# A change to a kernel

A Trainium2 kernel in raw Bass. Each change is traced through the code before it is run; then its result is given, and at the end why.

## The inputs

From the reference program:

~~~python
D_MODEL = 1024
BATCH = 1
SEQ = 512
DEPTH = 2
HEAD_DIM = 64
N_ATTN_HEADS = 8
ATTN_WIDTH = N_ATTN_HEADS * HEAD_DIM
DILATED_PATTERNS = ((128, 1), (512, 4), (2048, 16))
ROPE_THETA = 10000.0
NEG_INF = -1e30
N_DELTA_HEADS = 4
DELTA_DK = 128
DELTA_DV = 128
DELTA_K_WIDTH = N_DELTA_HEADS * DELTA_DK
DELTA_V_WIDTH = N_DELTA_HEADS * DELTA_DV
DELTA_CONV = 4
DELTA_CHUNK = 64
MIX_WIDTH = ATTN_WIDTH + DELTA_V_WIDTH
IN_COLS = 3 * ATTN_WIDTH + 2 * DELTA_K_WIDTH + 2 * DELTA_V_WIDTH + 2 * N_DELTA_HEADS
D_FF = 2816
FFN_CONV = 3
EPS = 1e-6
CHUNK = 64
POOL_WIDTH = D_MODEL // 2
POOL_WINDOWS = (2, 4, 8, 16)
N_POOL_GROUPS = len(POOL_WINDOWS)
POOL_GROUP = POOL_WIDTH // N_POOL_GROUPS
ATTN_WIDTH_2 = D_MODEL - POOL_WIDTH
N_HEADS = ATTN_WIDTH_2 // HEAD_DIM
ROPE_DIM = HEAD_DIM // 4
ROPE_THETA_2 = 500000.0
IDX_HEADS = 8
IDX_DIM = 64
IDX_ROPE_DIM = IDX_DIM // 4
TOPK_MAX = 256
Q_BLOCK = 64
D_FF_2 = 4 * D_MODEL
IN_WIDTH = sum(SPLITS)
def setup_inputs(seed=0):
    out = dict(first_inputs(seed))
    for name, value in second_inputs(seed + 1).items():
        if name != "x":
            out[name + "_2"] = value
    return out
def setup_inputs(seed=0):
    import zlib
    import numpy as np
    out = dict(_drawn_inputs(seed))
    spreads = {}
    factors = {'ffn_conv_b': 3.306,
     'g_pre_mix_2': 3.429,
     'pool_scale_2': 4.934,
     'g_post_mix_2': 4.716,
     'g_pre_ffn_2': 4.478,
     'g_post_ffn_2': 5.022}
    for name, (base, spread) in spreads.items():
        noise = np.random.default_rng([zlib.crc32(name.encode()), seed]).standard_normal(out[name].shape)
        drawn = base * np.exp(spread * noise) if base else spread * noise
        out[name] = __import__('jax').numpy.asarray(drawn.astype(out[name].dtype))
    for name, factor in factors.items():
        out[name] = (out[name] * factor).astype(out[name].dtype)
    return out
~~~

## The kernel

This version passes the check below. Parts that the changes do not touch are left out, as marked.

~~~python
from contextlib import ExitStack
import math
import numpy as np
import concourse.bass as bass
from concourse import mybir
F32 = mybir.dt.float32
F32R = mybir.dt.float32r
I32 = mybir.dt.int32
ALU = mybir.AluOpType
ACT = mybir.ActivationFunctionType
AX_X = mybir.AxisListType.X
P = 128
S = 512
D = 1024
KD = D // P
NT = S // P
LAYERS = 2
EPS = 1e-6
NEG = -1e30
REMOVED = -3e38
H1 = 8
HD = 64
HN = 4
CH = 64
NCH = S // CH
FF1 = 2816
NJ = FF1 // P
DCONV, FCONV = 4, 3
TOPK = 128
FF2 = 4096
NH2 = FF2 // P
HCH = 16
FCHUNKS = NH2 // HCH
U_IN = (28, 22)
POOL_U = 5
# ... lines 36 to 43 stand in the diff
SQ_NORM = ((0, 28), (0, 16))
SQ_OUT = ((20, 36), (8, 24))
ROOT, EXP, LOG, SILU = "sqrt_and_others", "exp_and_others", "natural_log", "silu_and_others"
SLOTS = 2 * 4 * NT + 3
# ... lines 48 to 59 left out
    second = []
# ... lines 61 to 66 left out
for _kind, _a, _k in ORDER:
# ... lines 68 to 76 left out
    return EVENT_OF["pre", t, k]
# ... lines 78 to 94 stand in the diff
         ("cos1", S), ("sin1", S), ("count", S), ("turn1", P), ("turn2", P),
         ("upto", P), ("even", 1), ("odd", 1), ("causal", P), ("level", 6 * P), ("icnt", 16)]
CAT, _o = {}, 0
for _n, _w in CONST:
# ... lines 99 to 106 left out
    at, o = {}, 0
    for n, w in table:
        at[n] = (o, w)
# ... lines 110 to 156 left out
        self.sem = ctx.enter_context(nc.semaphore(name))
        self.per, self.credit = per, credit
    def at(self, w, k):
        return self.credit + (LAYERS * self.per[0] if w.b else 0) + w.L * self.per[w.b] + k
class Where:
    def __init__(self, b, L):
        self.b, self.L = b, L
def build(nc, d):
    ctx = ExitStack()
    with ctx:
        def sb(name, shape, dt, c=ctx):
            return c.enter_context(nc.sbuf_tensor(name, shape, dt))
        def signal(name, first, second, credit=0):
            return Signal(ctx, nc, name, (first, second), credit)
# ... lines 171 to 176 left out
        hH = sb("hH", [P, KD, S], F32R)
        hL = sb("hL", [P, KD, S], F32R)
        raw = sb("raw", [P, 2, KD * P], F32)
        wH = sb("wH", [P, 2, KD * P], F32R)
        wL = sb("wL", [P, 2, KD * P], F32R)
        sq = sb("sq", [P, 2, S], F32)
        piece = sb("piece", [P, 2, S], F32)
# ... lines 184 to 214 left out
        with ExitStack() as share:
            mT2 = sb("mT2", [P, KD, S], F32, share)
            hidH2 = sb("hidH2", [P, HCH, S], F32R, share)
            hidL2 = sb("hidL2", [P, HCH, S], F32R, share)
# ... lines 219 to 231 stand in the diff
            pdL = sb("pdL", [P, 4, S], F32R, share)
# ... lines 233 to 235 left out
            pt2 = sb("pt2", [P, 2, S], F32, share)
# ... lines 237 to 242 stand in the diff
        DB = bank[0:3]
# ... lines 244 to 249 stand in the diff
        def prm(w, name, a, b):
            o = (PA2 if w.b else PA1)[name][0]
            return par[:, o + a:o + b]
        def prmd(w, name, i):
            return par[:, bass.ds(i + (PA2 if w.b else PA1)[name][0], 1)]
        loaded = [signal(f"loaded{s}", 16 * U1 // 2, 16 * U2 // 2) for s in range(2)]
        w_hi = signal("w_hi", U1, U2, 2)
        w_lo = signal("w_lo", U1, U2, 2)
        unit_done = signal("unit_done", U1, U2, 2)
        acc_free = [signal(f"acc_free{b}", GROUPS[0] // 2, (GROUPS[1] + 1 - b) // 2, 1) for b in range(2)]
        piece_ready = signal("piece_ready", *PIECES)
        piece_hi = signal("piece_hi", *PIECES)
        piece_lo = signal("piece_lo", *PIECES, 2)
# ... lines 263 to 283 left out
        turned = signal("turned", 12, 17)
# ... lines 285 to 291 stand in the diff
        pv_done = signal("pv_done", 32, 32)
        oa_read = signal("oa_read", 32, 32)
        tro_done = signal("tro_done", 16, 16)
# ... lines 295 to 317 left out
        glu_in = signal("glu_in", 2 * NJ, 0)
# ... lines 319 to 325 stand in the diff
        const_in = ctx.enter_context(nc.semaphore("const_in"))
        const_rest = ctx.enter_context(nc.semaphore("const_rest"))
# ... lines 328 to 332 left out
        def heads(ap):
# ... lines 334 to 344 left out
        def tile4(a, t):
# ... lines 346 to 352 stand in the diff
            o = P * (i * (i + 1) // 2)
            return bias2[:, o:o + P * (i + 1)]
        def att_step(n):
            return n // 2 % 4, n // 8, n % 2
        def att_place(w, i, dst):
            f0 = ATT[w.b][7]
            return dst[:, f0:f0 + 4, i * P:i * P + P]
# ... lines 360 to 373 left out
        DSTAT = bank[3:7]
# ... lines 375 to 385 left out
        def turn_of(b, u):
            if b == 0:
# ... lines 388 to 394 stand in the diff
        block = ctx.enter_context(nc.Block())
        @block.sync
        def _(sp):
            sp.dma_start(const[:, 0:CONST_FIRST], d["const"][:, 0:CONST_FIRST]).then_inc(const_in, 16)
# ... lines 399 to 405 stand in the diff
                sp.dma_start(x[:, 2 * q:2 * q + 2, :], d["x"][:, 2 * q:2 * q + 2, :]).then_inc(x_in[q], 16)
            sp.dma_start(const[:, CONST_FIRST:CONST_W], d["const"][:, CONST_FIRST:CONST_W]).then_inc(const_rest, 16)
# ... lines 408 to 419 stand in the diff
            sp.dma_start(d["out"], x[:, :, :]).then_inc(stored, 16)
            sp.wait_ge(stored, 16)
            for s in range(2):
                sp.wait_ge(loaded[s].sem, loaded[s].at(Where(1, LAYERS), 16))
            sp.wait_ge(par_loaded.sem, par_loaded.at(Where(1, LAYERS), 16))
        @block.gpsimd
        def _(pool):
            for ring in (w_lo, piece_lo):
                pool.nop().then_inc(ring.sem, ring.credit)
            def w_low(w, i2, s):
                pool.wait_ge(w_hi.sem, w_hi.at(w, 2 * i2 + s + 1))
                pool.wait_ge(unit_done.sem, unit_done.at(w, 2 * i2 + s - 1))
                pool.tensor_tensor(wL[:, s, :], raw[:, s, :], wH[:, s, :].bitcast(F32),
# ... lines 433 to 438 stand in the diff
            def layer_params(w):
                pool.wait_ge(par_in.sem, par_in.at(w, 1))
                pool.wait_ge(h_low.sem, h_low.at(w, KD))
                pool.dma_start(par_next[:, :], d["par"][w.L + (w.b * LAYERS + 1)]).then_inc(par_loaded.sem, 16)
# ... lines 443 to 455 left out
            for L in range(LAYERS):
# ... lines 457 to 486 left out
                with pool.Fori(0, 12) as i:
                    for s in range(2):
                        next_low(w, 40 + i, s)
            for L in range(LAYERS):
# ... lines 491 to 515 stand in the diff
                            next_low(w, 15 + 16 * c + i, s)
                            piece_low(w, N_HID2 + HCH * c + i * 2 + s, s, hidL2[:, bass.ds(i * 2 + s, 1), :],
                                      hidH2[:, bass.ds(i * 2 + s, 1), :])
# ... lines 519 to 522 left out
        def _(act):
            for ring in (w_hi, unit_done, *acc_free, sq_used, sc_read, turn_done, ix_used):
                act.nop().then_inc(ring.sem, ring.credit)
            def w_high(w, i2, s):
# ... lines 527 to 532 stand in the diff
                act.preload_act_table_set(name)
            def unit_wait(w, i2, s):
                act.wait_ge(unit_done.sem, unit_done.at(w, 2 * i2 + s + 1))
            def piece_high(w, n, s, dst, shape=lambda ap: ap):
                act.wait_ge(piece_ready.sem, piece_ready.at(w, n + 1))
                act.activation(dst, shape(piece[:, s, :]), ACT.Copy).then_inc(piece_hi.sem, 1)
            def square(w, r, s, src):
                act.wait_ge(sq_used.sem, sq_used.at(w, r - 1))
                act.activation(sq[:, s, :], src, ACT.Square).then_inc(sq_ready.sem, 1)
# ... lines 542 to 566 left out
            def turn_input(w, j, i2, s, bank_i, a2, scale):
                unit_wait(w, i2, s)
                act.wait_ge(turn_done.sem, turn_done.at(w, j - 1))
                act.activation(turn_src(w.b, j), ACC[bank_i][:, :], ACT.Copy,
                               scale=scale).then_inc(acc_free[bank_i].sem, 1)
# ... lines 572 to 581 stand in the diff
                    act.wait_ge(pt_done.sem, pt_done.at(w, m + 1))
                    if m >= 2:
# ... lines 584 to 592 stand in the diff
                act.activation(MT[w.b][:, k, :], ACC[bank_i][:, :], ACT.Copy)
                act.drain().then_inc(acc_free[bank_i].sem, 1)
# ... lines 595 to 613 left out
            for L in range(LAYERS):
# ... lines 615 to 720 left out
                for k in range(KD):
# ... lines 722 to 726 left out
                    if k < KD - 1:
                        next_high(w, 40 + y // 2, y % 2)
                output_root(w, 1)
                next_high(w, 51, 1)
# ... lines 731 to 760 stand in the diff
                for c in range(FCHUNKS):
# ... lines 762 to 768 stand in the diff
                                           ACT.Square).then_inc(piece_hi.sem, 1)
                            next_high(w, i + 15 + 16 * c, s)
                    for k in range(KD):
                        bk = (49 + k) % 2
                        next_high(w, k + 23 + 16 * c, 0)
                        unit_wait(w, k + 23 + 16 * c, 1)
# ... lines 775 to 781 stand in the diff
                output_root(w, 1)
                next_high(w, 46, 1)
        @block.vector
        def _(dve):
            def new_piece(w, n):
                dve.wait_ge(piece_lo.sem, piece_lo.at(w, n - 1))
            def low(w, half, k):
# ... lines 789 to 815 left out
            def sum_output(w, half, of_bank=None):
                r0 = SQ_OUT[w.b][half]
                for k in range(KD):
                    if of_bank:
                        of_bank(k)
                    if 1 <= k < KD - 1:
                        dve.wait_ge(sq_ready.sem, sq_ready.at(w, r0 + k + 1))
                        first = sq[:, 0, :] if k == 1 else SQ_SUM[w.b][:, :]
                        dve.tensor_tensor(SQ_SUM[w.b][:, :], first, sq[:, k % 2, :],
                                          ALU.add).then_inc(sq_used.sem, 2 if k == 1 else 1)
                        dve.drain()
                dve.drain().then_inc(sq_summed.sem, 1)
# ... lines 828 to 861 left out
            def attention(w, n):
                q, k, v, sc, pt, ao, st, _, n0 = ATT[w.b]
                if n < 32:
                    wd = P * (att_step(n)[1] + 1)
                    c = n % 4
                    dve.wait_ge(sc_done.sem, sc_done.at(w, n + 1))
                    if n >= 2:
# ... lines 869 to 889 stand in the diff
                    new_piece(w, n0 + f)
                    dve.tensor_copy(piece[:, f % 2, :], TRO[:, :]).then_inc(piece_ready.sem, 1)
            def convolve(w, c):
                u = c + 12
                dve.wait_ge(conv_in.sem, conv_in.at(w, c + 1))
                for lag in (1, 2, 3):
                    last = dve.scalar_tensor_tensor(xconv(c)[:, lag:S], ACC[u % 2][:, 0:S - lag],
# ... lines 897 to 937 left out
            def delta_pre(w, t, k):
                e = ev_pre(t, k)
                psum, free = heads(DB[e % 3][:, :]), d_free[e % 3].sem
                E, A, X, XT = (r[t % 2][:, :, :] for r in (eb, ab, xb, xtb))
# ... lines 942 to 1024 left out
            for L in range(LAYERS):
# ... lines 1026 to 1073 left out
                with dve.Fori(0, NJ // 2) as i:
                    for q in range(2):
                        for s in range(2):
# ... lines 1077 to 1081 left out
                            for lag in (1, 2):
                                last = dve.scalar_tensor_tensor(
# ... lines 1084 to 1092 left out
                        dve.tensor_tensor(piece[:, q, :], mT1[:, 2 * q, :], mT1[:, 2 * q + 1, :],
                                          ALU.mult).then_inc(piece_ready.sem, 1)
                sum_output(w, 1)
# ... lines 1096 to 1102 stand in the diff
                else:
                    dve.scalar_tensor_tensor(score, r, iw[:, i, h:h + 1], score, ALU.mult,
                                             ALU.add).then_inc(ix_used.sem, 1)
# ... lines 1106 to 1112 left out
            def top_round(rounds):
# ... lines 1114 to 1119 left out
                for i in [i for i, r in rounds if r == TOPK // 8 - 1]:
                    score = bias_of(1, i)
# ... lines 1122 to 1125 left out
            def gate_scale(w):
                dve.wait_ge(gates_done.sem, gates_done.at(w, 1))
# ... lines 1128 to 1133 stand in the diff
                unit_scaled(w, POOL_U + g, u, acc_free[(POOL_U + g) % 2].sem)
                dve.drain()
                src = u
                for step in range(g + 1):
                    lag, dst = 1 << step, sc2[:, step % 2, :]
# ... lines 1139 to 1141 left out
                    src = dst
# ... lines 1143 to 1148 left out
                dve.drain().then_inc(piece_ready.sem, 1)
            for L in range(LAYERS):
# ... lines 1151 to 1157 stand in the diff
                        gate_scale(w)
                    for y in IX_AT.get(u + 1, ()):
                        index_score(w, y)
# ... lines 1161 to 1182 stand in the diff
                    with dve.Fori(0, HCH // 2) as i:
                        for s in range(2):
                            bk = (33 + s) % 2
                            dve.wait_ge(unit_done.sem, unit_done.at(w, i * 2 + 30 + 32 * c + s + 1))
# ... lines 1187 to 1189 left out
                def add_chunk(k):
                    bk = (49 + k) % 2
# ... lines 1192 to 1196 left out
        def _(pe):
            pe.wait_ge(const_in, 16)
            ident = cst("ident")
            def unit(w, i2, s, bk, a2, tiles, rhs_hi, rhs_lo, first=True, last=True, pieces=None, w0=0, done=True,
                     between=(), whole=(0, 0)):
                pe.wait_ge(w_lo.sem, w_lo.at(w, 2 * i2 + s + 1))
                if first:
                    pe.wait_ge(acc_free[bk].sem, acc_free[bk].at(w, a2))
                for k in range(tiles):
                    if pieces is not None:
                        n = whole[1] if whole[0] <= k < whole[1] else k + 1
                        pe.wait_ge(piece_lo.sem, piece_lo.at(w, pieces + n))
                    c = (w0 + k) * P
                    for j, (wt, rhs) in enumerate(((wH, rhs_hi(k)), (wL, rhs_hi(k)), (wH, rhs_lo(k)))):
                        mm = pe.matmul(ACC[bk][:, :], wt[:, s, c:c + P], rhs, start=first and k == 0 and j == 0,
                                       stop=last and k == tiles - 1 and j == 2)
                    for n, small in enumerate(between):
                        if k == n + tiles - 1 - len(between):
                            small()
                if done is None:
                    return mm
                mm.then_inc(unit_done.sem, 1)
# ... lines 1219 to 1236 left out
            def first_pair(w, i2, banks, a2, half):
                r0 = SQ_NORM[w.b][half]
                for s in range(2):
                    pe.wait_ge(w_lo.sem, w_lo.at(w, 2 * i2 + s + 1))
                    pe.wait_ge(acc_free[banks[s]].sem, acc_free[banks[s]].at(w, a2[s]))
                for k in range(KD):
                    c = k * P
                    pe.wait_ge(h_high.sem, h_high.at(w, KD * half + k + 1))
                    for s in range(2):
                        for j, wt in enumerate((wH, wL)):
                            pe.matmul(ACC[banks[s]][:, :], wt[:, s, c:c + P], hH[:, k, :], start=k == 0 and j == 0,
                                      stop=False)
                    pe.wait_ge(sq_ready.sem, sq_ready.at(w, r0 + k + 1))
                    add_token_sums(STAT, sq[:, k % 2, :], k == 0, k == KD - 1).then_inc(sq_used.sem, 1)
                for s in range(2):
                    for k in range(KD):
                        if s == 0:
                            if k == KD // 2:
                                norm_scale(w, half)
                            pe.wait_ge(h_low.sem, h_low.at(w, KD * half + k + 1))
                        mm = pe.matmul(ACC[banks[s]][:, :], wH[:, s, k * P:k * P + P], hL[:, k, :], start=False,
                                       stop=k == KD - 1)
                    mm.then_inc(unit_done.sem, 1)
# ... lines 1260 to 1278 left out
            def index_logits(w, y):
# ... lines 1280 to 1284 left out
                p0 = h % 2 * HD
                pe.matmul((PT, OA)[y % 2][:, 0:P * (i + 1)], iqT[p0:p0 + HD, h // 2, i * P:i * P + P],
# ... lines 1287 to 1294 stand in the diff
                else:
                    for t in range(NT):
                        tr = pe.transpose(SC[j % 2][:, t * P:t * P + P], src[:, t * P:t * P + P], ident)
                    tr.then_inc(turned.sem, 1)
            def narrow(w):
                pe.wait_ge(gw_lo.sem, gw_lo.at(w, 1))
                for k in range(KD):
                    for j, (a, g) in enumerate(((hH, gwH), (hH, gwL), (hL, gwH))):
                        mm = pe.matmul(TRO[0:8, :], g[:, k * 8:k * 8 + 8], a[:, k, :],
                                       start=k == 0 and j == 0, stop=k == KD - 1 and j == 2)
                mm.then_inc(gates_raw.sem, 1)
            def narrow_turn(w):
                for t in range(NT):
                    tr = pe.transpose(OA[:, t * 8:t * 8 + 8], gates_place(w.b)[:, t * P:t * P + P], ident[0:8, 0:8])
                tr.then_inc(gates_done.sem, 1)
# ... lines 1310 to 1316 stand in the diff
                    if n_ == 0:
                        pe.wait_ge(turn_done.sem, turn_done.at(w, (12, 17)[w.b]))
                    if 1:
# ... lines 1320 to 1325 stand in the diff
                    pe.wait_ge(prob.sem, prob.at(w, m + 1))
                    if m:
                        pe.wait_ge(pt_copied.sem, pt_copied.at(w, m))
# ... lines 1329 to 1334 stand in the diff
                    pe.wait_ge(pt_copied.sem, pt_copied.at(w, m + 1))
                    if m:
                        pe.wait_ge(oa_read.sem, oa_read.at(w, m))
                    for j in range(i + 1):
                        mm = pe.matmul(OA[:, 0:HD], pt[:, m % 2, j * P:j * P + P],
# ... lines 1340 to 1368 left out
            def delta_pre(w, t, k):
# ... lines 1370 to 1377 left out
                LT, A, X, XT, M = (r[t % 2] for r in (eb, ab, xb, xtb, mb))
# ... lines 1379 to 1440 left out
            with pe.Fori(0, LAYERS) as L:
# ... lines 1442 to 1489 left out
                with pe.Fori(0, KD // 2) as i:
                    for m in range(2):
                        for u in range(3):
                            y = 3 * m + u
                            unit(w, i * 3 + 40 + y // 2, y % 2, m, i + 40, min(8, NJ - 8 * u),
                                 lambda k, u=u: hidH1[:, 8 * u + k, :], lambda k, u=u: hidL1[:, 8 * u + k, :],
                                 first=u == 0, last=u == 2, pieces=N_HID1 + 8 * u if m == 0 else None)
                output_sum(w, 1)
# ... lines 1498 to 1507 stand in the diff
                        turn(w, turn_of(1, u - 1))
                    if u == 0:
# ... lines 1510 to 1540 stand in the diff
                output_sum(w, 1)
# ... lines 1542 to 1555 left out
    w0, w1, par0, par1 = [], [], [], []
# ... lines 1557 to 1602 left out
~~~

## The check

Each version is built for the chip and then run in the instruction-level simulator with its race detector on. The run must end, and the outputs must be finite and agree with the reference within bounds. A version can fail by a data race, a semaphore race, a deadlock, NaN or inf, wrong values, a read of memory that it has not written, or a refusal by the build. The simulator fills memory that was never written with NaN and refuses most reads of bytes that still belong to an earlier tile.

## Change 1, to the kernel above

~~~diff
--- before.py
+++ after.py
@@ -36,8 +36,13 @@
 U1 = 28 + 8 + 2 * NJ + 3 * KD
 U2 = 22 + 8 + NH2 + 2 * KD * FCHUNKS
 UNITS = (U1, U2)
-G_IN = (28, 25)
-GROUPS = (28 + 8 + 2 * NJ + KD, 25 + 8 + NH2 + KD * FCHUNKS)
+GROUPS = (28 + 8 + 2 * NJ + KD, 21 + 16 + NH2 + KD * FCHUNKS)
+WPOOL, IN2, HALF_A, HALF_B, FF_2 = 11, 22, 22, 26, 30
+G_HALF, G_FF2 = 21, 37
+def tensor_of(p):
+    return p if p < WPOOL else IN2 - 1 if p == WPOOL else p - 1
+def group_of(b, u):
+    return u - (b == 1 and u > WPOOL)
 N_ATT1, N_DN1, N_HID1 = 0, 4, 8
 N_PD2, N_PY2, N_ATT2, N_HID2 = 0, 4, 8, 12
 PIECES = (8 + NJ, 12 + NH2)
@@ -78,17 +83,27 @@
 def ev_scan(c, j):
     return EVENT_OF["scan", c, j]
 IX_AT, _y = {}, 0
-for _u, _n in ((6, 3), (7, 6), (8, 6), (9, 6), (10, 6), (11, 5)):
+for _u, _n in ((6, 3), (7, 6), (8, 6), (9, 6), (10, 6), (12, 5)):
     IX_AT[_u] = tuple(range(_y, _y + _n))
     _y += _n
 assert _y == 32
-TOP_AT, _r = {}, 0
-for _u, _n in ((9, 1), (10, 1), (11, 1), (12, 1), (13, 1), (14, 2), (15, 2), (16, 2), (17, 2), (18, 2), (19, 1)):
-    TOP_AT[_u] = [[(1, r), (2, r)] for r in range(_r, _r + _n)]
+TOP_AT, TOP_STEPS, _r, _r3 = {}, {}, 0, 0
+for _u in range(10, IN2):
+    _n, _n3 = 1 + (_u >= 18), int(_u >= 12)
+    TOP_AT[_u] = [[(1, r), (2, r)] + [(3, q) for q in range(_r3, _r3 + _n3)][r - _r:r - _r + 1]
+                  for r in range(_r, _r + _n)]
     _r += _n
+    _r3 += _n3
 assert _r == TOPK // 8
-TOP_AT[20] = [[(3, 0)]]
-TOP_STEPS = {(r - 1) * 22 // 15 + 1: [(3, r)] for r in range(1, TOPK // 8)}
+for _i, _q in enumerate(range(_r3, TOPK // 8)):
+    TOP_STEPS[2 * _i + 1] = [(3, _q)]
+FILL, _f = [], 0
+for _n in range(SLOTS):
+    _k = min(4 * KD - _f, (2, 1)[_n % 2] if _n < 16 else (1, 0)[_n % 2])
+    FILL.append(tuple(range(_f, _f + _k)))
+    _f += _k
+assert _f == 4 * KD
+HALVES_AT = {n: [i // 4 for i in steps if i % 4 == 3] for n, steps in enumerate(FILL)}
 TWO_PI = (6.28125, 0.0019350051879882812, 2 * math.pi - 6.28125 - 0.0019350051879882812)
 PI_BELOW = 3.1415925
 CONST = [("ident", P), ("ones", P), ("invf", 1), ("eps", 1), ("one", 1), ("qscale", 1), ("halfpi", 1),
@@ -219,13 +234,14 @@
             relu = sb("relu", [P, 2, S], F32, share)
             sq_sum2 = sb("sq_sum2", [P, S], F32, share)
         with ExitStack() as share:
+            sb("hold_mT2", [P, KD, S], F32, share)
             qT2 = sb("qT2", [P, 4, S], F32, share)
             kT2 = sb("kT2", [P, 4, S], F32, share)
             v2 = sb("v2", [P, NT, S], F32, share)
             iqT = sb("iqT", [P, 4, S], F32, share)
             ikT = sb("ikT", [P, S], F32, share)
             bias2 = sb("bias2", [P, 10 * P], F32, share)
-            ir = sb("ir", [P, 2, S], F32, share)
+            ir = sb("ir", [P, 4, S], F32, share)
             pu = sb("pu", [P, 2, S], F32, share)
             turn2 = sb("turn2_in", [P, 2, S], F32, share)
             pdH = sb("pdH", [P, 4, S], F32R, share)
@@ -237,6 +253,8 @@
             ao2 = sb("ao2", [P, 2, P], F32, share)
             st2 = sb("st2", [P, 17], F32, share)
             rope_r2 = sb("rope_r2", [P, 2, S], F32, share)
+            pwH = sb("pwH", [P, S], F32R, share)
+            pwL = sb("pwL", [P, S], F32R, share)
         bank = [ctx.enter_context(nc.psum_tensor(f"bank{i}", [P, S], F32)) for i in range(8)]
         ACC = bank[0:2]
         STAT = bank[2]
@@ -244,6 +262,7 @@
         SC = bank[3:5]
         PT, OA, TRO = bank[5:8]
         OSUM, R1, WARM = bank[5], bank[6], bank[4]
+        MIX = (bank[2], bank[7])
         def cst(name, a=0, b=None):
             o, n = CAT[name]
             return const[:, o + a:o + (n if b is None else b)]
@@ -285,7 +304,7 @@
         turn_done = signal("turn_done", 12, 17, 2)
         sc_done = signal("sc_done", 32, 32)
         sc_read = signal("sc_read", 32, 32, 2)
-        nmax = signal("nmax", 32, 32)
+        nmin = signal("nmin", 32, 32)
         prob = signal("prob", 32, 32)
         pt_done = signal("pt_done", 32, 32)
         pt_copied = signal("pt_copied", 32, 32)
@@ -319,7 +338,9 @@
         gelu_done = signal("gelu_done", NJ, 0)
         ix_done = signal("ix_done", 0, 32)
         ix_relu = signal("ix_relu", 0, 32)
-        ix_used = signal("ix_used", 0, 32, 2)
+        ix_used = signal("ix_used", 0, 32, 4)
+        half_done = signal("half_done", 0, 8)
+        rsum = signal("rsum", 32, 32)
         pool_done = signal("pool_done", 0, 4)
         cos_done = signal("cos_done", 0, 13)
         rope_scaled = signal("rope_scaled", 0, 1)
@@ -346,7 +367,7 @@
             return gv[:, a + 4 * t:a + 4 * t + 4]
         ao1 = rstd[:, 0:2 * P].rearrange("p (m c) -> p m c", c=P)
         ATT = ((qT1, kT1, v1, sc1, pt1, ao1, st1, 0, N_ATT1), (qT2, kT2, v2, sc2, pt2, ao2, st2, 4, N_ATT2))
-        MX, NMX, SUM, RS = 0, 4, 8, 12
+        MN, SUM, RS = 0, 4, 8
         def bias_of(b, i):
             if b == 0:
                 return cst("count", S - P * (i + 1), S)
@@ -388,7 +409,15 @@
                 return u if u < 12 else None
             if u < POOL_U:
                 return u
-            return u - 4 if POOL_U + 4 <= u < 21 else None
+            return None if u < POOL_U + 4 or u == WPOOL else u - 4 - (u > WPOOL)
+        def unit_of_turn(b, j):
+            return j if b == 0 or j < POOL_U else j + 4 + (j + 4 >= WPOOL)
+        def acc_of(w, u):
+            g = group_of(w.b, u)
+            return g % 2, g // 2
+        def half_at(h, second):
+            g = G_HALF + KD * second + h
+            return g % 2, g // 2
         N_ROT = (8, 13)
         MT = (mT1, mT2)
         SQ_SUM = (rstd, sq_sum2)
@@ -399,7 +428,8 @@
             def load(w, src, i2, s):
                 sp.wait_ge(w_hi.sem, w_hi.at(w, 2 * i2 + s - 1))
                 sp.wait_ge(w_lo.sem, w_lo.at(w, 2 * i2 + s - 1))
-                sp.dma_start(raw[:, s, :], src).then_inc(loaded[s].sem, 16)
+                dst = raw[:, s, :] if len(src.shape) == 2 else raw[:, s, :].rearrange("p (u c) -> p u c", u=2)
+                sp.dma_start(dst, src).then_inc(loaded[s].sem, 16)
             for s in range(2):
                 load(Where(0, 0), d["w0"][s], 0, s)
             for q in range(4):
@@ -408,12 +438,23 @@
             with sp.Fori(1, U1 // 2) as i:
                 for s in range(2):
                     load(Where(0, 0), d["w0"][i * 2 + s], i, s)
-            for b in range(2):
-                with sp.Fori(1 - b, LAYERS) as L:
-                    w = Where(b, L)
-                    with sp.Fori(0, UNITS[b] // 2) as i:
-                        for s in range(2):
-                            load(w, d[f"w{b}"][L * UNITS[b] + i * 2 + s], i, s)
+            with sp.Fori(1, LAYERS) as L:
+                with sp.Fori(0, U1 // 2) as i:
+                    for s in range(2):
+                        load(Where(0, L), d["w0"][L * U1 + i * 2 + s], i, s)
+            with sp.Fori(0, LAYERS) as L:
+                w = Where(1, L)
+                for p in range(FF_2):
+                    if p < IN2:
+                        src = d["w1"][L * U2 + tensor_of(p)]
+                    else:
+                        second, j = divmod(p - HALF_A, 4)
+                        src = d["w1"][bass.ds(L * U2 + IN2 + 2 * j, 2), :, 512 * second:512 * second + 512]
+                        src = src.rearrange("u p c -> p u c")
+                    load(w, src, p // 2, p % 2)
+                with sp.Fori(FF_2 // 2, U2 // 2) as i:
+                    for s in range(2):
+                        load(w, d["w1"][L * U2 + i * 2 + s], i, s)
             for s in range(2):
                 load(Where(1, LAYERS), d["w1"][s], 0, s)
             sp.wait_ge(x_ready.sem, x_ready.at(Where(1, LAYERS), 0))
@@ -433,6 +474,13 @@
                                    ALU.subtract).then_inc(w_lo.sem, 1)
             def next_low(w, i2, s):
                 w_low(w, i2 + 1, s)
+            def low_of(w, p):
+                if w.b and p == WPOOL:
+                    pool.wait_ge(w_hi.sem, w_hi.at(w, p + 1))
+                    pool.tensor_tensor(pwL[:, :], raw[:, p % 2, 0:S], pwH[:, :].bitcast(F32),
+                                       ALU.subtract).then_inc(w_lo.sem, 1)
+                else:
+                    w_low(w, p // 2, p % 2)
             def piece_low(w, n, s, dst, hi, shape=lambda ap: ap):
                 pool.wait_ge(piece_hi.sem, piece_hi.at(w, n + 1))
                 pool.tensor_tensor(dst, shape(piece[:, s, :]), hi.bitcast(F32), ALU.subtract).then_inc(piece_lo.sem, 1)
@@ -491,25 +539,30 @@
                 w = Where(1, L)
                 layer_params(w)
                 pool.wait_ge(rope_scaled.sem, rope_scaled.at(w, 1))
-                for u in range(21):
-                    next_low(w, u // 2, u % 2)
+                for u in range(IN2):
+                    low_of(w, u + 2)
                     j = turn_of(1, u)
                     if j is not None and j < N_ROT[1]:
-                        pool.wait_ge(acc_free[u % 2].sem, acc_free[u % 2].at(w, u // 2 + 1))
+                        bk, a = acc_of(w, u)
+                        pool.wait_ge(acc_free[bk].sem, acc_free[bk].at(w, a + 1))
                         pool.wait_ge(turn_done.sem, turn_done.at(w, j - 1))
                         pool.tensor_tensor(pt2[:, j % 2, :], turn_src(1, j), rope_r(1)[0],
                                            ALU.mult).then_inc(cos_done.sem, 1)
                     if 0 < u - POOL_U <= 4:
                         g = u - POOL_U - 1
                         piece_low(w, N_PD2 + g, g % 2, pdL[:, g, :], pdH[:, g, :])
-                for g in range(4):
-                    piece_low(w, N_PY2 + g, g % 2, hL[:, g, :], hH[:, g, :])
-                next_low(w, 10, 1)
-                for f in range(4):
-                    piece_low(w, N_ATT2 + f, f % 2, att_place(w, f, hL), att_place(w, f, hH), heads)
-                with pool.Fori(0, 4) as i:
-                    for s in range(2):
-                        next_low(w, 11 + i, s)
+                    if u in (WPOOL + 1, WPOOL + 2):
+                        for g in (0, 1) if u == WPOOL + 1 else (2, 3):
+                            piece_low(w, N_PY2 + g, g % 2, hL[:, g, :], hH[:, g, :])
+                for n in range(SLOTS):
+                    for h in HALVES_AT[n]:
+                        if h % 2:
+                            low_of(w, HALF_A + h // 2 + 2)
+                    if n % 8 == 2 and n >= 10:
+                        f = (n - 10) // 8
+                        piece_low(w, N_ATT2 + f, f % 2, att_place(w, f, hL), att_place(w, f, hH), heads)
+                for p in range(HALF_B, FF_2):
+                    low_of(w, p + 2)
                 for c in range(FCHUNKS):
                     with pool.Fori(0, HCH // 2) as i:
                         for s in range(2):
@@ -527,6 +580,12 @@
                 act.wait_ge(loaded[s].sem, loaded[s].at(w, 16 * (i2 + 1)))
                 act.wait_ge(unit_done.sem, unit_done.at(w, 2 * i2 + s - 1))
                 act.activation(wH[:, s, :], raw[:, s, :], ACT.Copy).then_inc(w_hi.sem, 1)
+            def high_of(w, p):
+                if w.b and p == WPOOL:
+                    act.wait_ge(loaded[p % 2].sem, loaded[p % 2].at(w, 16 * (p // 2 + 1)))
+                    act.activation(pwH[:, :], raw[:, p % 2, 0:S], ACT.Copy).then_inc(w_hi.sem, 1)
+                else:
+                    w_high(w, p // 2, p % 2)
             def next_high(w, i2, s):
                 w_high(w, i2 + 1, s)
             def use_table(name):
@@ -572,10 +631,10 @@
             def attention(w, n):
                 q, k, v, sc, pt, ao, st, _, _ = ATT[w.b]
                 if n < 32:
-                    act.wait_ge(nmax.sem, nmax.at(w, n + 1))
+                    act.wait_ge(nmin.sem, nmin.at(w, n + 1))
                     wd = P * (att_step(n)[1] + 1)
                     act.activation(sc[:, n % 2, 0:wd], sc[:, n % 2, 0:wd], ACT.Exp,
-                                   bias=st[:, NMX + n % 4:NMX + n % 4 + 1],
+                                   bias=st[:, MN + n % 4:MN + n % 4 + 1], scale=-1.0,
                                    accum_out=st[:, SUM + n % 4:SUM + n % 4 + 1]).then_inc(prob.sem, 1)
                 m = n - 1
                 if 0 <= m < 32:
@@ -584,9 +643,27 @@
                         act.wait_ge(pv_done.sem, pv_done.at(w, m - 1))
                     wd = P * (att_step(m)[1] + 1)
                     act.activation(pt[:, m % 2, 0:wd], PT[:, 0:wd], ACT.Copy).then_inc(pt_copied.sem, 1)
+                m = n - 2
+                if 0 <= m < 32:
+                    c, p = m % 4, m // 2
+                    act.wait_ge(pv_done.sem, pv_done.at(w, m + 1))
+                    act.wait_ge(rsum.sem, rsum.at(w, m + 1))
+                    if p >= 2:
+                        act.wait_ge(tro_done.sem, tro_done.at(w, p - 1))
+                    act.activation(ao[:, p % 2, m % 2 * HD:m % 2 * HD + HD], OA[:, 0:HD], ACT.Copy,
+                                   scale=st[:, RS + c:RS + c + 1]).then_inc(oa_read.sem, 1)
                 if n % 8 == 2 and n >= 10:
                     f = (n - 10) // 8
                     piece_high(w, ATT[w.b][8] + f, f % 2, att_place(w, f, hH), heads)
+            def first_half(w, h):
+                p, (bk, a) = HALF_A + h // 2, half_at(h, 0)
+                if h % 2:
+                    act.wait_ge(unit_done.sem, unit_done.at(w, p + 1))
+                else:
+                    act.wait_ge(half_done.sem, half_done.at(w, h // 2 + 1))
+                act.activation(mT2[:, h, :], ACC[bk][:, :], ACT.Copy).then_inc(acc_free[bk].sem, 1)
+                if h % 2:
+                    high_of(w, p + 2)
             def out_unit(w, k, s, j2, half, bank_i):
                 unit_wait(w, j2, s)
                 square(w, SQ_OUT[w.b][half] + k, k % 2, ACC[bank_i][:, :])
@@ -731,30 +808,34 @@
             for L in range(LAYERS):
                 w = Where(1, L)
                 norm(w, 0)
-                for u in range(21):
+                for u in range(IN2):
                     for y in IX_AT.get(u, ()):
                         wd = P * (y // 8 + 1)
                         act.wait_ge(ix_done.sem, ix_done.at(w, y + 1))
-                        act.wait_ge(ix_used.sem, ix_used.at(w, y - 1))
-                        act.activation(ir[:, y % 2, 0:wd], (PT, OA)[y % 2][:, 0:wd], ACT.Relu,
+                        act.wait_ge(ix_used.sem, ix_used.at(w, y - 3))
+                        act.activation(ir[:, y % 4, 0:wd], (PT, OA)[y % 2][:, 0:wd], ACT.Relu,
                                        scale=HD ** -0.5).then_inc(ix_relu.sem, 1)
                     j = turn_of(1, u)
                     if j is not None:
-                        turn_input(w, j, u // 2, u % 2, u % 2, u // 2, HD ** -0.5 if 5 <= j < 9 else 1.0)
-                    next_high(w, u // 2, u % 2)
+                        turn_input(w, j, u // 2, u % 2, *acc_of(w, u), HD ** -0.5 if 5 <= j < 9 else 1.0)
+                    high_of(w, u + 2)
                     if 0 < u - POOL_U <= 4:
                         g = u - POOL_U - 1
                         piece_high(w, N_PD2 + g, g % 2, pdH[:, g, :])
-                for g in range(4):
-                    piece_high(w, N_PY2 + g, g % 2, hH[:, g, :])
-                next_high(w, 10, 1)
+                    if u in (WPOOL + 1, WPOOL + 2):
+                        for g in (0, 1) if u == WPOOL + 1 else (2, 3):
+                            piece_high(w, N_PY2 + g, g % 2, hH[:, g, :])
                 for n in range(SLOTS):
+                    for h in HALVES_AT[n - 1] if n else ():
+                        first_half(w, h)
                     attention(w, n)
                 use_table(ROOT)
-                for k in range(KD):
-                    out_unit(w, k, k % 2, 11 + k // 2, 0, (25 + k) % 2)
-                    if k < KD - 1:
-                        next_high(w, 11 + k // 2, k % 2)
+                for h in range(KD):
+                    bk, a = half_at(h, 1)
+                    act.wait_ge(acc_free[bk].sem, acc_free[bk].at(w, a + 1))
+                    square(w, SQ_OUT[1][0] + h, h % 2, mT2[:, h, :])
+                    if h % 2 and h < KD - 1:
+                        high_of(w, HALF_B + h // 2 + 2)
                 output_root(w, 0)
                 next_high(w, 14, 1)
                 norm(w, 1)
@@ -762,7 +843,7 @@
                     with act.Fori(0, HCH // 2) as i:
                         for s in range(2):
                             bk, n = (33 + s) % 2, N_HID2 + HCH * c + s
-                            act.wait_ge(acc_free[bk].sem, acc_free[bk].at(w, i + 12 * c + 16 + s + 1))
+                            act.wait_ge(acc_free[bk].sem, acc_free[bk].at(w, i + 12 * c + 18 + s + 1))
                             act.wait_ge(piece_lo.sem, piece_lo.at(w, i * 2 + n - 1))
                             act.activation(piece[:, s, :], relu[:, s, :], ACT.Square).then_inc(piece_ready.sem, 1)
                             act.activation(hidH2[:, bass.ds(i * 2 + s, 1), :], relu[:, s, :],
@@ -775,7 +856,7 @@
                         if c == 0:
                             act.activation(mT2[:, k, :], ACC[bk][:, :], ACT.Copy).then_inc(acc_free[bk].sem, 1)
                         else:
-                            act.wait_ge(acc_free[bk].sem, acc_free[bk].at(w, k // 2 + 12 * c + 24 + k % 2 + 1))
+                            act.wait_ge(acc_free[bk].sem, acc_free[bk].at(w, k // 2 + 12 * c + 26 + k % 2 + 1))
                             square(w, SQ_OUT[1][1] + k, k % 2, mT2[:, k, :])
                         if c == 0 or k < KD - 1:
                             next_high(w, k + 23 + 16 * c, 1)
@@ -869,21 +950,14 @@
                         dve.wait_ge(pt_done.sem, pt_done.at(w, n - 1))
                     dve.memset(st[:, 16:17], 0.0)
                     dve.tensor_tensor_reduce(sc[:, n % 2, 0:wd], SC[n % 2][:, 0:wd], bias_of(w.b, att_step(n)[1]),
-                                             1.0, NEG, ALU.add, ALU.max,
-                                             st[:, MX + c:MX + c + 1]).then_inc(sc_read.sem, 1)
-                    dve.drain()
-                    dve.tensor_scalar(st[:, NMX + c:NMX + c + 1], st[:, MX + c:MX + c + 1], -1.0, None,
-                                      ALU.mult).then_inc(nmax.sem, 1)
-                m = n - 2
+                                             -1.0, -REMOVED, ALU.add, ALU.min,
+                                             st[:, MN + c:MN + c + 1]).then_inc(sc_read.sem, 1)
+                    dve.drain().then_inc(nmin.sem, 1)
+                m = n - 1
                 if 0 <= m < 32:
-                    c, p = m % 4, m // 2
-                    dve.wait_ge(pv_done.sem, pv_done.at(w, m + 1))
-                    dve.reciprocal(st[:, RS + c:RS + c + 1], st[:, SUM + c:SUM + c + 1])
-                    dve.drain()
-                    if p >= 2:
-                        dve.wait_ge(tro_done.sem, tro_done.at(w, p - 1))
-                    dve.tensor_scalar(ao[:, p % 2, m % 2 * HD:m % 2 * HD + HD], OA[:, 0:HD],
-                                      st[:, RS + c:RS + c + 1], None, ALU.mult).then_inc(oa_read.sem, 1)
+                    c = m % 4
+                    dve.wait_ge(prob.sem, prob.at(w, m + 1))
+                    dve.reciprocal(st[:, RS + c:RS + c + 1], st[:, SUM + c:SUM + c + 1]).then_inc(rsum.sem, 1)
                 if n % 8 == 2 and n >= 10:
                     f = (n - 10) // 8
                     dve.wait_ge(tro_done.sem, tro_done.at(w, 4 * f + 4))
@@ -1096,7 +1170,7 @@
                 residual(w, 1, "postff", layer_after(w))
             def index_score(w, y):
                 i, h = y // 8, y % 8
-                score, r = bias_of(1, i), ir[:, y % 2, 0:P * (i + 1)]
+                score, r = bias_of(1, i), ir[:, y % 4, 0:P * (i + 1)]
                 dve.wait_ge(ix_relu.sem, ix_relu.at(w, y + 1))
                 if h == 0:
                     dve.tensor_scalar(score, r, iw[:, i, 0:1], None, ALU.mult).then_inc(ix_used.sem, 1)
@@ -1128,6 +1202,18 @@
                 dve.tensor_scalar(iw[:, :, :], OA[:, 0:32].rearrange("p (t h) -> p t h", h=8),
                                   8 ** -0.5, None, ALU.mult)
                 dve.drain()
+            def pool_scaled(w, g):
+                dve.wait_ge(pool_done.sem, pool_done.at(w, g + 1))
+                new_piece(w, N_PY2 + g)
+                dve.tensor_scalar(piece[:, g % 2, :], MIX[g % 2][:, :], prm(w, "pscale", g, g + 1), None,
+                                  ALU.mult).then_inc(piece_ready.sem, 1)
+            def add_half(w, h):
+                p, (bk, a) = HALF_B + h // 2, half_at(h, 1)
+                if h % 2:
+                    dve.wait_ge(unit_done.sem, unit_done.at(w, p + 1))
+                else:
+                    dve.wait_ge(half_done.sem, half_done.at(w, 4 + h // 2 + 1))
+                dve.tensor_tensor(mT2[:, h, :], mT2[:, h, :], ACC[bk][:, :], ALU.add).then_inc(acc_free[bk].sem, 1)
             def pool_window(w, g):
                 win = 2 << g
                 u = pu[:, g % 2, :]
@@ -1151,7 +1237,7 @@
                 w = Where(1, L)
                 dve.wait_ge(rope_ready, 1)
                 norm_scales(w)
-                for u in range(21):
+                for u in range(IN2):
                     if u == 0:
                         copy_gates(w)
                     if u == 2:
@@ -1161,22 +1247,18 @@
                     j = turn_of(1, u)
                     if j is not None:
                         turn_finish(w, j)
-                    else:
+                    elif u != WPOOL:
                         pool_window(w, u - POOL_U)
+                    if u in (WPOOL, WPOOL + 1):
+                        for g in (0, 1) if u == WPOOL else (2, 3):
+                            pool_scaled(w, g)
                     for rounds in TOP_AT.get(u, ()):
                         top_round(rounds)
-                for g in range(4):
-                    a = 21 + g
-                    dve.wait_ge(pool_done.sem, pool_done.at(w, g + 1))
-                    new_piece(w, N_PY2 + g)
-                    dve.tensor_scalar(piece[:, g % 2, :], ACC[a % 2][:, :], prm(w, "pscale", g, g + 1), None,
-                                      ALU.mult).then_inc(acc_free[a % 2].sem, 1)
-                    dve.drain().then_inc(piece_ready.sem, 1)
                 for n in range(SLOTS):
                     attention(w, n)
                     if n in TOP_STEPS:
                         top_round(TOP_STEPS[n])
-                sum_output(w, 0)
+                sum_output(w, 0, lambda h: add_half(w, h))
                 residual(w, 0, "post", (w, 1))
                 dve.wait_ge(rstd_ready.sem, rstd_ready.at(w, 2))
                 for c in range(FCHUNKS):
@@ -1287,8 +1369,8 @@
                           ikT[p0:p0 + HD, 0:P * (i + 1)], start=True, stop=True).then_inc(ix_done.sem, 1)
             def turn(w, j):
                 src = turn_src(w.b, j)
-                u = j if w.b == 0 or j < POOL_U else j + 4
-                pe.wait_ge(acc_free[u % 2].sem, acc_free[u % 2].at(w, u // 2 + 1))
+                bk, a = acc_of(w, unit_of_turn(w.b, j))
+                pe.wait_ge(acc_free[bk].sem, acc_free[bk].at(w, a + 1))
                 if j < N_ROT[w.b]:
                     pe.matmul(SC[j % 2][:, :], cst("turn2" if w.b else "turn1"), src, start=True,
                               stop=True).then_inc(turned.sem, 1)
@@ -1310,7 +1392,32 @@
             def keep_warm(free, n):
                 for _ in range(n):
                     pe.matmul(free[:, 0:P], cst("ones"), ident, start=True, stop=True)
-            def attention(w, n):
+            def pool_mix(w, g):
+                if g == 0:
+                    pe.wait_ge(w_lo.sem, w_lo.at(w, WPOOL + 1))
+                pe.wait_ge(piece_lo.sem, piece_lo.at(w, N_PD2 + g + 1))
+                if g >= 2:
+                    pe.wait_ge(piece_ready.sem, piece_ready.at(w, N_PY2 + g - 1))
+                c = g * P
+                pe.matmul(MIX[g % 2][:, :], pwH[:, c:c + P], pdH[:, g, :], start=True, stop=False)
+                pe.matmul(MIX[g % 2][:, :], pwL[:, c:c + P], pdH[:, g, :], start=False, stop=False)
+                pe.matmul(MIX[g % 2][:, :], pwH[:, c:c + P], pdL[:, g, :], start=False,
+                          stop=True).then_inc(pool_done.sem, 1)
+            def half_step(w, h, k, second):
+                p, (bk, a) = (HALF_B if second else HALF_A) + h // 2, half_at(h, second)
+                if k == 0:
+                    if h % 2 == 0:
+                        pe.wait_ge(w_lo.sem, w_lo.at(w, p + 1))
+                    pe.wait_ge(acc_free[bk].sem, acc_free[bk].at(w, a))
+                    if h == 0:
+                        pe.wait_ge(piece_lo.sem, piece_lo.at(w, (N_ATT2 if second else N_PY2) + 4))
+                c, kk = h % 2 * 512 + k * P, k + 4 * second
+                pe.matmul(ACC[bk][:, :], wH[:, p % 2, c:c + P], hH[:, kk, :], start=k == 0, stop=False)
+                pe.matmul(ACC[bk][:, :], wL[:, p % 2, c:c + P], hH[:, kk, :], start=False, stop=False)
+                mm = pe.matmul(ACC[bk][:, :], wH[:, p % 2, c:c + P], hL[:, kk, :], start=False, stop=k == 3)
+                if k == 3:
+                    mm.then_inc(unit_done.sem if h % 2 else half_done.sem, 1)
+            def attention(w, n, fill=()):
                 q, k, v, sc, pt, ao, st, _, n0 = ATT[w.b]
                 for n_ in (n,) if n < 32 else ():
                     f, i, h = att_step(n_)
@@ -1320,6 +1427,8 @@
                         pe.wait_ge(sc_read.sem, sc_read.at(w, n - 1))
                     pe.matmul(SC[n_ % 2][:, 0:P * (i + 1)], q[h * HD:h * HD + HD, f, i * P:i * P + P],
                               k[h * HD:h * HD + HD, f, 0:P * (i + 1)], start=True, stop=True).then_inc(sc_done.sem, 1)
+                for i in fill[0:1]:
+                    half_step(w, i // 4, i % 4, 0)
                 m = n - 1
                 if 0 <= m < 32:
                     f, i, h = att_step(m)
@@ -1329,6 +1438,8 @@
                     for j in range(i + 1):
                         tr = pe.transpose(PT[:, j * P:j * P + P], sc[:, m % 2, j * P:j * P + P], ident)
                     tr.then_inc(pt_done.sem, 1)
+                for i in fill[1:2]:
+                    half_step(w, i // 4, i % 4, 0)
                 m = n - 2
                 if 0 <= m < 32:
                     f, i, h = att_step(m)
@@ -1498,10 +1609,17 @@
             with pe.Fori(0, LAYERS) as L:
                 w = Where(1, L)
                 first_pair(w, 0, (0, 1), (0, 0), 0)
-                for u in range(21):
-                    if u > 1:
-                        unit(w, u // 2, u % 2, u % 2, u // 2, KD, h_hi, h_lo,
+                for u in range(IN2):
+                    if u == WPOOL:
+                        for g in (0, 1):
+                            pool_mix(w, g)
+                        pe.nop().then_inc(unit_done.sem, 1)
+                    elif u > 1:
+                        unit(w, u // 2, u % 2, *acc_of(w, u), KD, h_hi, h_lo,
                              between=[lambda y=y: index_logits(w, y) for y in IX_AT.get(u, ())])
+                    if u == WPOOL + 1:
+                        for g in (2, 3):
+                            pool_mix(w, g)
                     if u == 2:
                         pe.wait_ge(gates_copied.sem, gates_copied.at(w, 1))
                     if u and turn_of(1, u - 1) is not None:
@@ -1510,31 +1628,24 @@
                         narrow(w)
                     if u == 2:
                         narrow_turn(w)
-                turn(w, turn_of(1, 20))
-                for g in range(4):
-                    a = 21 + g
-                    mm = unit(w, 10, 1, a % 2, a // 2, 1, lambda k, g=g: pdH[:, g, :], lambda k, g=g: pdL[:, g, :],
-                              pieces=N_PD2 + g, w0=g, done=None)
-                    mm.then_inc(pool_done.sem, 1)
-                pe.wait_ge(pool_done.sem, pool_done.at(w, 4))
-                pe.nop().then_inc(unit_done.sem, 1)
+                turn(w, turn_of(1, IN2 - 1))
                 for n in range(SLOTS):
-                    attention(w, n)
-                    keep_warm(STAT, 3)
-                with pe.Fori(0, KD // 2) as i:
-                    for s in range(2):
-                        unit(w, i + 11, s, (25 + s) % 2, i + 12 + s, KD, h_hi, h_lo, pieces=(N_PY2, None)[s],
-                             whole=(4, 8))
+                    attention(w, n, FILL[n])
+                    if n < 16:
+                        keep_warm(STAT, 1)
+                for h in range(KD):
+                    for k in range(4):
+                        half_step(w, h, k, 1)
                 output_sum(w, 0)
-                first_pair(w, 15, (1, 0), (16, 17), 1)
+                first_pair(w, 15, (1, 0), (18, 19), 1)
                 for c in range(FCHUNKS):
                     with pe.Fori(1 - c, HCH // 2) as i:
                         for s in range(2):
-                            unit(w, i + 15 + 16 * c, s, (33 + s) % 2, i + 12 * c + 16 + s, KD, h_hi, h_lo)
+                            unit(w, i + 15 + 16 * c, s, (33 + s) % 2, i + 12 * c + 18 + s, KD, h_hi, h_lo)
                     with pe.Fori(0, KD // 2) as i:
                         for m in range(2):
                             for s in range(2):
-                                unit(w, i * 2 + 23 + 16 * c + m, s, (49 + m) % 2, i + 12 * c + 24 + m, KD,
+                                unit(w, i * 2 + 23 + 16 * c + m, s, (49 + m) % 2, i + 12 * c + 26 + m, KD,
                                      lambda k, s=s: hidH2[:, 8 * s + k, :], lambda k, s=s: hidL2[:, 8 * s + k, :],
                                      first=s == 0, last=s == 1,
                                      pieces=N_HID2 + HCH * c + 8 * s if m == 0 else None)
~~~

### Trace

1. The diff, hunk by hunk.
- Constants: GROUPS[1] becomes 21+16+32+16 = 85. WPOOL=11, IN2=22, and the half units sit at positions 22..29. IX_AT, TOP_AT, TOP_STEPS, FILL and HALVES_AT change.
- SBUF: `hold_mT2`, four-slot `ir`, `pwH` and `pwL` are added. PSUM: `MIX = (bank[2], bank[7])`.
- Signals: `nmin`, `half_done` and `rsum` are added, and `ix_used` gets credit 4. Among the new helpers are `unit_of_turn`, `acc_of` and `half_at`.
- SP: the pool weight is loaded at position 11, and two-tensor half loads go into `raw`.
- Pool: `low_of`; the PY2 pieces move to u=12,13; the lows of half positions 24..27 move into the attention slots.
- ACT: `high_of`; exp with scale -1; the scaled `OA` copy; `first_half`; PY2 highs at u=12,13.
- DVE: the min reduction, the reciprocal with `rsum`, `pool_scaled` at u=11,12, and `add_half`.
- PE: `pool_mix` at u=11,12, `half_step`, fills, and new group numbers.

2. Group counts. Units 0..21 without 11 give groups 0..20. Halves give 21..36. `first_pair(w, 15, (1, 0), (18, 19), 1)` takes groups 37 and 38: 37 is bank 1, a=18, and 38 is bank 0, a=19. The hidden units of c=0 run 37..52, outputs start at 53 (bank 1, 26), c=1 starts at 61 (30 = 12+18), and its outputs start at 77 (38 = 26+12). The end is 85, so bank 0 has 43 and bank 1 has 42, as `(GROUPS[1] + 1 - b) // 2` gives. These agree.

3. Loads. Positions 0..10 take tensors 0..10, 11 takes 21, and 12..21 take 11..20. Half position 22 takes tensors 22,23, columns 0..511, as [P,2,512]; position 26 takes the same pair, columns 512..1023. `half_step` reads column `h % 2 * 512 + k * P`, which matches. `raw` slot reuse waits for `w_hi` and `w_lo` at p-1, so tensor p-2 has been split. `pwH` and `pwL` are written at position 11 before `pool_mix` waits `w_lo` at 12. The preceding layer's readers ended long before, since ACT has by then waited on later `unit_done` counts.

4. `mT2` is now written during attention. It is the first tensor of its own stack, and `hold_mT2` is the first of the other, so the range is kept free. The full space sum cannot be formed from the printed lines.

5. Softmax change. The stored score is -(s+bias), reduced by min from 3e38, so MN = -max. Exp with scale -1 and bias MN gives exp(s - max). `rsum` is incremented on the reciprocal, after `prob` is waited on; ACT waits for `rsum` and `pv_done` before reading `OA`. This is consistent.

6. Index scores. IX_AT[12] holds y=27..31. DVE consumes these at u=11, before `pool_scaled`. Is there a cycle? PE runs mixes 0 and 1 at u=11 without needing DVE's u=11 work, then unit 12 issues the logits. ACT does the ReLU at the head of u=12, before its `piece_high` calls. DVE then goes on to `pool_scaled(0)` and `(1)`, which feed `pool_mix(2)` and `(3)`. No cycle. The rounds for row 3 begin at u=12, after y=31. The count is 8 rounds for u=10..17 and 8 for u=18..21, 16 in all.

7. The PY2 pieces. Removed: after the whole `for u in range(21)` loop, ACT ran `piece_high(w, N_PY2 + g, g % 2, hH[:, g, :])`, with the input units already done. Added in ACT's loop: `if u in (WPOOL + 1, WPOOL + 2):` with the same destination `hH[:, g, :]`, thus g=0,1 at u=12 and g=2,3 at u=13. Pool likewise writes `hL[:, g, :]` at those u.
Does anyone still need the old hH? PE runs `unit(w, u // 2, u % 2, *acc_of(w, u), KD, h_hi, h_lo, ...)` for u=13..21. The definition of `h_hi` is left out. However, the removed output units used `h_hi, h_lo` with `pieces=(N_PY2, None)[s]` and `whole=(4, 8)` to read exactly the PY2 and attention pieces in hH/hL. `first_pair` also reads `hH[:, k, :]` as the input of the same projection. So `h_hi(0)` is `hH[:, 0, :]`.

8. What orders ACT's write at u=12 against unit 13? ACT has waited `unit_done` for unit 12 and `piece_ready` for PY2 piece 0, which comes from `pool_mix(0)` at u=11. Neither covers unit 13. PE's unit 13 waits `w_lo` at 14, made by Pool at u=11, and `acc_free` for group 12 (bank 0, a=6), released with unit 10. It waits for no piece signal, because `pieces` is None. The ACT write of hH[0] and the PE read of hH[0] in unit 13 are therefore unordered both ways.

9. Could a later wait hide it? Unit 15 is group 14, bank 0, and needs the release of unit 13 by `turn_input` at ACT's u=13. That stands after ACT's u=12 writes of hH[0] and hH[1]. Units 15..21 therefore read overwritten tiles on every schedule, and their projections would be wrong even without the race. The DVE piece for g=0 is ready early, so unit 13 or 14 is in flight around the write. Engines are independent processors and only semaphores order them, as the Trainium skill's "Architecture — The Big Picture" states.

10. Remaining places, briefly. `MIX[0]` is STAT, whose sums were consumed by the norm before. `MIX[1]` is TRO, used by `narrow` at u=0 and copied out before `gates_copied` is waited at u=2. Slot reuse for g>=2 waits `piece_ready` at N_PY2+g-1, which is the DVE read of mix g-2. `add_half` at h odd waits `unit_done` at p+1 and at h even waits `half_done`, with distinct banks by group parity.

11. Weighing. Group counts, loads, softmax and index order close. The PY2 tiles are written into hH/hL while PE still has nine input units to read from them. That yields unordered SBUF accesses first, in layer 0 of the second block, and wrong projections behind them. With the race detector on, the forecast is a data race, with wrong values as the second manifestation of the same fault.

Verdict before the run: it fails with a data race (chance of passing: 4 in 100).

### Result

The version failed with a semaphore race.

~~~text
SemaphoreRace: Activation (I-3954) waits for semaphore $104 unit_done >= 221, which can be met by PE (I-13063) (incremented it to 221) and also by PE (I-13085) (incremented it to 222): on hardware the wait may pass after either.
~~~

## Trying a fix

For block 1, layer 0, `unit_done.at(w, k)` is 2 + 2*104 + k = 210 + k. Activation's wait for 221 is therefore for unit 10. PE I-13063 is that unit's last matmul, and I-13085, raising it to 222, is the `pe.nop()` at `WPOOL`. The change dropped the wait on `pool_done` before this nop. A nop does not wait for earlier matmuls to complete, so its increment may come before unit 10's. A wait for mixes 0 and 1 restores that order and also keeps the nop after its own position's work. Steps 7 to 9 hold as well: PY2 pieces overwrite `hH` and `hL` before units 13 to 21, which likely read them through `h_hi` and `h_lo`. `pdH` and `pdL` can take those pieces, each tile being free after its mix.

~~~diff
--- before.py
+++ after.py
@@ -554,5 +554,5 @@
                     if u in (WPOOL + 1, WPOOL + 2):
                         for g in (0, 1) if u == WPOOL + 1 else (2, 3):
-                            piece_low(w, N_PY2 + g, g % 2, hL[:, g, :], hH[:, g, :])
+                            piece_low(w, N_PY2 + g, g % 2, pdL[:, g, :], pdH[:, g, :])
                 for n in range(SLOTS):
                     for h in HALVES_AT[n]:
@@ -825,5 +825,5 @@
                     if u in (WPOOL + 1, WPOOL + 2):
                         for g in (0, 1) if u == WPOOL + 1 else (2, 3):
-                            piece_high(w, N_PY2 + g, g % 2, hH[:, g, :])
+                            piece_high(w, N_PY2 + g, g % 2, pdH[:, g, :])
                 for n in range(SLOTS):
                     for h in HALVES_AT[n - 1] if n else ():
@@ -1413,7 +1413,8 @@
                         pe.wait_ge(piece_lo.sem, piece_lo.at(w, (N_ATT2 if second else N_PY2) + 4))
                 c, kk = h % 2 * 512 + k * P, k + 4 * second
-                pe.matmul(ACC[bk][:, :], wH[:, p % 2, c:c + P], hH[:, kk, :], start=k == 0, stop=False)
-                pe.matmul(ACC[bk][:, :], wL[:, p % 2, c:c + P], hH[:, kk, :], start=False, stop=False)
-                mm = pe.matmul(ACC[bk][:, :], wH[:, p % 2, c:c + P], hL[:, kk, :], start=False, stop=k == 3)
+                hi, lo = (hH, hL) if second else (pdH, pdL)
+                pe.matmul(ACC[bk][:, :], wH[:, p % 2, c:c + P], hi[:, kk, :], start=k == 0, stop=False)
+                pe.matmul(ACC[bk][:, :], wL[:, p % 2, c:c + P], hi[:, kk, :], start=False, stop=False)
+                mm = pe.matmul(ACC[bk][:, :], wH[:, p % 2, c:c + P], lo[:, kk, :], start=False, stop=k == 3)
                 if k == 3:
                     mm.then_inc(unit_done.sem if h % 2 else half_done.sem, 1)
@@ -1614,4 +1615,5 @@
                         for g in (0, 1):
                             pool_mix(w, g)
+                        pe.wait_ge(pool_done.sem, pool_done.at(w, 2))
                         pe.nop().then_inc(unit_done.sem, 1)
                     elif u > 1:
~~~

The nop now follows the completion of mix 1 and so of unit 10. The wait needs only earlier PE matmuls, so it adds no cycle. Each PY2 write follows its own mix through `pool_done` and `piece_ready`, and the first halves wait for all four pieces. No count and no SBUF size changes. What remains is a third fault in left-out lines or in the new attention order, which this stop may have hidden. Chance of passing: 77 in 100.

The patched version passed the check.

The patched version passed; it was not run on a chip. The restored wait cures the race and keeps the early mixes. It gives up an overlap: PE issues nothing after mix 1 until that mix completes. The move to `pdH` and `pdL` was not tested alone and rests on the left-out `h_hi`. "before units 13 to 21" is too wide: no printed wait puts those writes before units 13 and 14.

## Why change 1 failed

The rule comes from the Trainium skill's PSUM page: a `nop` is a sequencer instruction, which waits only until earlier work is dispatched. Before the change, `pe.wait_ge(pool_done.sem, pool_done.at(w, 4))` stood directly ahead of it, and matmuls complete in program order.

A chip could be harmed too (not run): ACT could copy a partial bank 0, collide with the PE's write there, or overwrite `wH[:, 0, :]` in use.

The trace in hindsight. No step examined the `nop`. Step 1 leaves it out of PE's line, and step 10 checks the mixes without their count on `unit_done`. The increment at position 11 was silently taken as a completion like any other.

Step 11 calls the hH overwrite first, yet it starts at u = 12, after the u = 11 `nop`. Its finding in steps 7 to 9 holds on recount, with `h_hi` inferred there from its other uses: nothing orders ACT's write of `hH[:, 0, :]` against unit 13, and unit 15 follows that write. No run shows that fault separately. The patched version moves the PY2 pieces to `pdH` and `pdL` in the same try as the wait. The other counts in steps 2, 3 and 6 stand.

To carry over. When a change moves a `nop` that increments a semaphore shared with matmuls, or drops a wait ahead of it, check that its increment is still ordered after the matmul increments that another engine's wait counts without it, or after that wait itself. A wait ahead of the `nop` on its own engine that proves those matmuls complete gives the first order, and so does putting the increment on a drain instead.
